# A change to a kernel

A Trainium2 kernel in Tile. Each change is traced through the code before it is run; then its result is given, and at the end why.

## The inputs

From the reference program:

~~~python
D_MODEL = 1024
BATCH = 1
SEQ = 512
DEPTH = 2
CTX_LEN = 256
GRID_W = 64
EPS = 1e-6
N_MOD = 9
D_FF = 2816
FNET_GROUPS = 4
FNET_GROUP_DIM = 128
FNET_DIM = FNET_GROUPS * FNET_GROUP_DIM
NA_HEADS = 8
NA_HEAD_DIM = 64
NA_DIM = NA_HEADS * NA_HEAD_DIM
NA_KH = 8
NA_KW = 16
AB_IN_DIM = FNET_DIM + 3 * NA_DIM
AB_OUT_DIM = FNET_DIM + NA_DIM
MLA_HEADS = 8
MLA_NOPE = 128
MLA_ROPE = 64
MLA_V = 128
MLA_Q_RANK = 384
MLA_KV_RANK = 128
MLA_IN_DIM = MLA_Q_RANK + MLA_KV_RANK + MLA_ROPE
ROPE_BASE = 10000.0
Q_BLOCK = 128
N_EVEN = (DEPTH + 1) // 2
N_ODD = DEPTH // 2
kernel_name = "hybrid_fnet_natten_mla_macaron_dit"
_drawn_inputs = setup_inputs
def setup_inputs(seed: int = 0) -> dict:
    key = jax.random.key(seed)
    ks = jax.random.split(key, 24)
    f32 = jnp.float32
    def nrm(k, shape, std):
        return jax.random.normal(k, shape, f32) * std
    return {
        "x": nrm(ks[0], (BATCH, SEQ, D_MODEL), 1.0),
        "c": nrm(ks[1], (BATCH, D_MODEL), 1.0),
        "ctx": nrm(ks[2], (BATCH, CTX_LEN, D_MODEL), 1.0),
        "c_ctx": nrm(ks[3], (D_MODEL,), 1.0),
        "ada_w": nrm(ks[4], (DEPTH, D_MODEL, N_MOD * D_MODEL), 0.5 * D_MODEL ** -0.5),
        "ada_b": nrm(ks[5], (DEPTH, N_MOD * D_MODEL), 0.02),
        "norm_g": 1.0 + nrm(ks[6], (DEPTH, 3, D_MODEL), 0.02),
        "ffn_w_gate": nrm(ks[7], (DEPTH, 2, D_MODEL, D_FF), D_MODEL ** -0.5),
        "ffn_w_up": nrm(ks[8], (DEPTH, 2, D_MODEL, D_FF), D_MODEL ** -0.5),
        "ffn_w_down": nrm(ks[9], (DEPTH, 2, D_FF, D_MODEL), D_FF ** -0.5),
        "ab_w_in": nrm(ks[10], (N_EVEN, D_MODEL, AB_IN_DIM), D_MODEL ** -0.5),
        "ab_rpb": nrm(ks[11], (N_EVEN, NA_HEADS, 2 * NA_KH - 1, 2 * NA_KW - 1), 0.1),
        "ab_w_out": nrm(ks[12], (N_EVEN, AB_OUT_DIM, D_MODEL), AB_OUT_DIM ** -0.5),
        "mla_w_in": nrm(ks[13], (N_ODD, D_MODEL, MLA_IN_DIM), D_MODEL ** -0.5),
        "mla_g_q": 1.0 + nrm(ks[14], (N_ODD, MLA_Q_RANK), 0.02),
        "mla_g_kv": 1.0 + nrm(ks[15], (N_ODD, MLA_KV_RANK), 0.02),
        "mla_w_uq": nrm(ks[16], (N_ODD, MLA_Q_RANK, MLA_HEADS * (MLA_NOPE + MLA_ROPE)), MLA_Q_RANK ** -0.5),
        "mla_w_uk": nrm(ks[17], (N_ODD, MLA_KV_RANK, MLA_HEADS * MLA_NOPE), MLA_KV_RANK ** -0.5),
        "mla_w_uv": nrm(ks[18], (N_ODD, MLA_KV_RANK, MLA_HEADS * MLA_V), MLA_KV_RANK ** -0.5),
        "mla_w_o": nrm(ks[19], (N_ODD, MLA_HEADS * MLA_V, D_MODEL), (MLA_HEADS * MLA_V) ** -0.5),
        "final_g": 1.0 + nrm(ks[20], (D_MODEL,), 0.02),
    }
def setup_inputs(seed=0):
    import zlib
    import numpy as np
    out = dict(_drawn_inputs(seed))
    spreads = {}
    factors = {'ctx': 2.76,
     'norm_g': 8.0,
     'ab_rpb': 8.0,
     'mla_g_q': 8.0,
     'mla_g_kv': 8.0,
     'final_g': 2.956}
    for name, (base, spread) in spreads.items():
        noise = np.random.default_rng([zlib.crc32(name.encode()), seed]).standard_normal(out[name].shape)
        drawn = base * np.exp(spread * noise) if base else spread * noise
        out[name] = __import__('jax').numpy.asarray(drawn.astype(out[name].dtype))
    for name, factor in factors.items():
        out[name] = (out[name] * factor).astype(out[name].dtype)
    return out
~~~

## The kernel

This version passes the check below. Parts that the changes do not touch are left out, as marked.

~~~python
from contextlib import ExitStack, contextmanager
import numpy as np
import concourse.bass as bass
import concourse.tile as tile
from concourse import mybir
from concourse.masks import make_identity
F32 = mybir.dt.float32
F32R = mybir.dt.float32r
AF = mybir.ActivationFunctionType
ALU = mybir.AluOpType
AX = mybir.AxisListType
P = 128
D = 1024
KD = D // P
SEQ = 512
CTX = 256
T = SEQ + CTX
FF = 2816
NF = FF // P
EPS = 1e-6
NEG = -1e30
LAT = (0, SEQ, 0)
CTXG = (SEQ, CTX, 1)
BOTH = (LAT, CTXG)
HALVES = ((0, 256, 0), (256, 256, 0))
NH = 260
NC = 130
def _program(tc, A, stages=None):
    nc = tc.nc
    es = ExitStack()
    PS = bass.MemoryType.PSUM
    def pool(name, bufs, stack=es, **kw):
        return stack.enter_context(tc.tile_pool(name=name, bufs=bufs, **kw))
# ... lines 34 to 40 left out
    def psum_scope(**tags):
        with ExitStack() as st:
            old = dict(psum)
            for tag, bufs in tags.items():
                psum[tag] = pool("ps_" + tag, bufs, st, space=PS)
            yield
            psum.clear()
            psum.update(old)
    def bgt():
        return psum["bg"].tile([P, 1024], F32, name="bg")
    def smt(tag="sm"):
        return psum[tag].tile([P, 512], F32, name=tag)
    ident = const.tile([P, P], F32, name="ident")
    make_identity(nc, ident)
    ones = const.tile([P, P], F32, name="ones")
    nc.vector.memset(ones, 1.0)
    eps = const.tile([P, 1], F32, name="eps")
    nc.vector.memset(eps, EPS)
    def cload(name, shape):
        t = const.tile(shape, F32, name="c_" + name)
        nc.scalar.dma_start(t, A[name])
        return t
# ... lines 63 to 68 left out
    sc = const.tile([P, KD, 2], F32, name="sc")
    nc.scalar.activation(sc, cond, AF.Silu)
    def make_sel(p):
        sel = p.tile([P, KD, 4, 32], F32R, name="sel")
        nc.vector.memset(sel.bitcast(F32), 0.0)
        for q in range(4):
            nc.scalar.copy(sel[:, :, q, 0:2], sc)
            nc.vector.tensor_tensor(sel[:, :, q, 2:4], sc, sel[:, :, q, 0:2].bitcast(F32), op=ALU.subtract)
        return sel
    onesel = const.tile([P, 2, 4, 32], F32R, name="onesel")
# ... lines 79 to 82 left out
    for k in range(KD):
        xk.append(const.tile([P, T], F32, name=f"x{k}"))
    def xload(k, g):
        sl = slice(g[0], g[0] + g[1])
        nc.sync.dma_start(xk[k][:, sl], A["xT"][k][:, sl])
    mod = [[const.tile([P, KD, 2], F32, name=f"mod{l}_{m}") for m in range(9)] for l in range(2)]
    amul = [[const.tile([P, KD, 2], F32, name=f"am{l}_{j}") for j in range(3)] for l in range(2)]
    def split(hi, lo, src, eng=None):
        nc.scalar.copy(hi, src)
        (eng or nc.vector).tensor_tensor(lo, src, hi.bitcast(F32), op=ALU.subtract)
    def wsplit(src, cols=512):
        hi = wp.tile([P, 512], F32R, name="whi")
        lo = wp.tile([P, 512], F32R, name="wlo")
        split(hi[:, :cols], lo[:, :cols], src)
        return hi, lo
    def wraw(src, ring=None):
        w = (ring or w32p).tile([P, 512], F32, name="w32")
        w = w[:, :src.shape[-1]]
        nc.sync.dma_start(w, src)
        return w
    def wload(src, ring=None):
        cols = src.shape[-1]
        out = []
        for c in range(0, cols, 512):
            n = min(512, cols - c)
            out.append(wsplit(wraw(src[:, c:c + n], ring), n))
        return out
    def wcols(w, c0, n=P):
        t, o = divmod(c0, 512)
        return [z[:, o:o + n] for z in w[t]]
    def mod_done(l, m):
        j, kind = divmod(m, 3)
        if kind == 1:
            nc.vector.scalar_tensor_tensor(amul[l][j], mod[l][m], 1.0, ng[:, 3 * l + j],
                                           op0=ALU.add, op1=ALU.mult)
        if kind == 2 and j != 1:
            nc.vector.tensor_scalar(mod[l][m], mod[l][m], 0.5, None, op0=ALU.mult)
    def mod_spread(l, m, ps, ncol, tpool, half=None):
        cols = 1024 if half is None else 512
        k0 = 4 * (half or 0)
        ks = slice(k0, k0 + cols // P)
        t = tpool.tile([P, cols], F32, name="gt", bufs=1)
# ... lines 125 to 135 left out
    def gemv_first(sel, tpool, ring):
        for m in (1, 0):
            ps = bgt()
            for k in range(KD):
                w = wload(A["ada_w"][0, k * P:(k + 1) * P, m * D:(m + 1) * D], ring=ring)
                xload(k, LAT if m == 1 else CTXG)
                st_ = sel[:, k].rearrange("p a b -> p (a b)")
                for half in range(2):
                    c = slice(half * 512, (half + 1) * 512)
                    nc.tensor.matmul(ps[:, c], st_, w[half][0], start=(k == 0), stop=False)
                    nc.tensor.matmul(ps[:, c], st_, w[half][1], start=False, stop=(k == KD - 1))
            mod_spread(0, m, ps, 4, tpool)
    def graw(src, p):
        w = p.tile([P, 512], F32, name="gw", bufs=2)
        nc.sync.dma_start(w, src)
        return w
    def gemv(l, m, acc_pool):
        for half in range(2):
            cols = slice(m * D + half * 512, m * D + (half + 1) * 512)
            acc = [acc_pool.tile([P, 512], F32, name=f"gacc{v}", bufs=1) for v in range(2)]
            for k in range(KD):
                w = graw(A["ada_w"][l, k * P:(k + 1) * P, cols], acc_pool)
                for v in range(2):
                    if k == 0:
                        nc.vector.tensor_scalar(acc[v], w, sc[:, k, v:v + 1], None, op0=ALU.mult)
                    else:
                        nc.vector.scalar_tensor_tensor(acc[v], w, sc[:, k, v:v + 1], acc[v],
                                                       op0=ALU.mult, op1=ALU.add)
                if k < KD - 1:
                    yield
            ps = smt("nr")
            for v in range(2):
                hi, lo = wsplit(acc[v])
                st_ = onesel[:, v].rearrange("p a b -> p (a b)")
                nc.tensor.matmul(ps, st_, hi, start=(v == 0), stop=False)
                nc.tensor.matmul(ps, st_, lo, start=False, stop=(v == 1))
            mod_spread(l, m, ps, 2, acc_pool, half)
            yield
    def gemv_pe(l, m, acc_pool, sel):
        for half in range(2):
            cols = slice(m * D + half * 512, m * D + (half + 1) * 512)
            ps = smt("nr")
            for k in range(KD):
                hi, lo = wsplit(graw(A["ada_w"][l, k * P:(k + 1) * P, cols], acc_pool))
                st_ = sel[:, k].rearrange("p a b -> p (a b)")
                nc.tensor.matmul(ps, st_, hi, start=(k == 0), stop=False)
                nc.tensor.matmul(ps, st_, lo, start=False, stop=(k == KD - 1))
                if k < KD - 1:
                    yield
            mod_spread(l, m, ps, 4, acc_pool, half)
            yield
    def rms_rows(srcs, n, dim, np_, adder=None, tag="sm"):
        adder = adder or nc.vector
        acc = np_.tile([P, 512], F32, name="acc", bufs=2)
        for i, s in enumerate(srcs):
            if i == 0:
                nc.scalar.activation(acc[:, :n], s, AF.Square)
            else:
                sq = np_.tile([P, 512], F32, name="sq", bufs=2)
# ... lines 195 to 200 left out
        st = tiny.tile([P, 12], F32, name="st")
# ... lines 202 to 209 left out
        dg = np_.tile([P, 512], F32, name="dg", bufs=1)
# ... lines 211 to 215 left out
    def norm(l, j, groups, hh, hl, np_):
        a = amul[l][j]
        sh = mod[l][3 * j]
        def one(t0, n, v, tag):
            with tc.high_priority(offset=400):
                pb = rms_rows([xk[k][:, t0:t0 + n] for k in range(KD)], n, D, np_, nc.gpsimd, tag)
            for k in range(KD):
                s = slice(t0, t0 + n)
                tmp = np_.tile([P, 512], F32, name="tmp", bufs=2)
                nc.vector.scalar_tensor_tensor(tmp[:, :n], xk[k][:, s], a[:, k, v:v + 1], pb[:, :n],
                                               op0=ALU.mult, op1=ALU.mult)
                hi, lo = hx(hh, k, t0, n), hx(hl, k, t0, n)
                nc.scalar.activation(hi, tmp[:, :n], AF.Identity, bias=sh[:, k, v:v + 1])
                nc.vector.scalar_tensor_tensor(lo, tmp[:, :n], sh[:, k, v:v + 1], hi.bitcast(F32),
                                               op0=ALU.add, op1=ALU.subtract)
        for i, (t0, n, v) in enumerate(groups):
            one(t0, n, v, "sm" if i else "nr")
    def mm3(out, whi, wlo, xhi, xlo, first=True, last=True, more=False):
        nc.tensor.matmul(out, whi, xhi, start=first, stop=False, skip_group_check=more)
        nc.tensor.matmul(out, whi, xlo, start=False, stop=False, skip_group_check=more)
        nc.tensor.matmul(out, wlo, xhi, start=False, stop=last, skip_group_check=more)
    def proj(outs, wts, hh, hl, groups, group_major=False):
        both = list(zip(outs, wts))
        if group_major:
            order = [(k, groups[0], b) for k in range(KD) for b in both]
            order += [(k, g, b) for g in groups[1:] for b in both for k in range(KD)]
        else:
            order = [(k, g, b) for k in range(KD) for g in groups for b in both]
        for k, (t0, n, v), (ps, w) in order:
            mm3(ps[:, t0:t0 + n], *wcols(w, k * P), hx(hh, k, t0, n), hx(hl, k, t0, n),
                k == 0, k == KD - 1)
    def down(acts, wts, gate, groups, ds=range(KD)):
        na = len(acts)
        for d in ds:
            pd = [smt() for _ in groups]
            for p, (t0, n, v) in zip(pd, groups):
                s = slice(t0, t0 + n)
                for i in range(na):
                    mm3(p[:, :n], *wcols(wts[i], d * P), acts[i][0][:, s], acts[i][1][:, s],
                        i == 0, i == na - 1)
                nc.vector.scalar_tensor_tensor(xk[d][:, s], p[:, :n], gate[:, d, v:v + 1], xk[d][:, s],
                                               op0=ALU.mult, op1=ALU.add)
    def hpool(stack):
        hp = [pool(f"hp{g}", 1, stack) for g in range(2)]
        out = []
        for z in "hl":
            out.append([[hp[g].tile([P, n], F32R, name=f"h{z}{g}{k}") for k in range(KD)]
                        for g, n in enumerate((SEQ, CTX))])
        return out
    def hx(h, k, t0, n):
        return h[0][k][:, t0:t0 + n] if t0 < SEQ else h[1][k][:, t0 - SEQ:t0 - SEQ + n]
    def wnorm(l, j, groups, nh, hp, cp, np_):
        a = amul[l][j]
        sh = mod[l][3 * j]
        B = {nm: ([hp.tile([P, nh], F32R, name=f"{nm}h{k}") for k in range(4)], [None] * 4)
             for nm in ("B11", "B21", "B22", "T1", "T2", "T3", "T4")}
        raw = {}
        def stage(name, k, kk, c0, c1, t0, v, pb, o=0):
            if (name, k) not in raw:
                raw[name, k] = (cp.tile([P, nh], F32, name="c") if name == "B21" else
                                hp.tile([P, nh], F32, name=f"r{name}{k}"))
            dst = raw[name, k][:, o:o + c1 - c0]
            nc.vector.scalar_tensor_tensor(dst, xk[kk][:, c0:c1], a[:, kk, v:v + 1], pb[:, c0 - t0:c1 - t0],
                                           op0=ALU.mult, op1=ALU.mult)
            nc.scalar.activation(dst, dst, AF.Identity, bias=sh[:, kk, v:v + 1])
        def block(name, k, src, home=None):
            tag = f"r{home}{k}" if home else f"{name}l{k}"
            B[name][1][k] = hp.tile([P, nh], F32R, name=f"{name}l{k}", tag=tag)
            split(B[name][0][k], B[name][1][k], raw[src, k])
        def sub(eng, k, dst, x, y):
            eng.tensor_tensor(raw[dst, k], raw[x, k], raw[y, k], op=ALU.subtract)
        def rms(t0, n, v, tag):
            with tc.high_priority(offset=400):
                return rms_rows([xk[k][:, t0:t0 + n] for k in range(KD)], n, D, np_, nc.gpsimd, tag)
        (t0, n, v), (t1, n1, v1) = groups
        pb = rms(t0, n, v, "nr")
        for h, nm in enumerate(("B11", "B21")):
            for k in range(4):
                stage(nm, k, 4 * h + k, 0, nh, 0, v, pb)
                block(nm, k, nm)
        if n > nh:
            for h, nm in enumerate(("B12", "B22")):
                for k in range(4):
                    stage(nm, k, 4 * h + k, nh, n, 0, v, pb)
        pb = rms(t1, n1, v1, "sm")
        for k in range(4):
            stage("B12", k, k, t1, t1 + n1, t1, v1, pb, t1 - nh)
            stage("B22", k, 4 + k, t1, t1 + n1, t1, v1, pb, t1 - nh)
            block("B22", k, "B22")
            sub(nc.vector, k, "B11", "B12", "B11")
            sub(nc.gpsimd, k, "B12", "B22", "B12")
            sub(nc.vector, k, "B22", "B22", "B11")
            block("T1", k, "B11")
        for k in range(4):
            sub(nc.gpsimd, k, "B21", "B21", "B22")
        for k in range(4):
            block("T2", k, "B22", "B11")
        for k in range(4):
            block("T3", k, "B12", "B22")
        for k in range(4):
            block("T4", k, "B21", "B12")
        return B
    def ffn(l, s, groups, parts, mods=(), first=False):
        n_all = sum(g[1] for g in groups)
        nh = n_all // 2
        np2 = NF // 2
        wi = 2 * l + s
        gate = mod[l][6 * s + 2]
        halves = (slice(0, nh), slice(nh, 2 * nh))
        with ExitStack() as st:
            if first:
                with ExitStack() as s0:
                    gemv_first(make_sel(pool("selp", 1, s0)), pool("g0", 1, s0), pool("ring", 14, s0))
            ap = pool("ap", 4, st, side="right")
            hp = pool("hp", 1, st)
            sp = pool("sp", 2, st)
            cp = pool("cp", 8, st)
            with ExitStack() as s0:
                B = wnorm(l, 2 * s, parts, nh, hp, cp, pool("np", 1, s0, side="right"))
            gs = ExitStack()
            if first:
                sel = make_sel(pool("selp", 1, gs, side="right"))
            gp = [pool("gp", 1, gs, side="right")]
            acts = {}
            def steps():
                if first:
                    yield from gemv_pe(l, 2, gp[0], sel)
                    gs.close()
                    gp[0] = pool("gp", 1, gs, side="right")
                for (l_, m_) in mods:
                    yield from gemv(l_, m_, gp[0])
            pump = steps()
            total = 2 * KD * (len(mods) + first)
            rate = total / (14.0 * (np2 - 2))
            done = [0.0]
            live = []
            def tick(n=1.0):
                if not live:
                    return
                done[0] += n * rate
                while done[0] >= 1:
                    next(pump, None)
                    done[0] -= 1
            class Mat:
                def __init__(self, kind, j, mate=None):
                    self.kind, self.j, self.mate = kind, j, mate
                    a11, a12 = self.load(0)
                    self.src = {1: a11, 2: a12, 3: a12, 6: a11}
                    self.xy = bgt()
                    self.X, self.Y = self.xy[:, 0:nh], self.xy[:, 512:512 + nh]
                    self.c, self.val, self.did = {}, {}, set()
                def load(self, i):
                    src = A["ffn_gu"][wi, self.kind, 2 * self.j + i]
                    return [wraw(src[:, t * 512:(t + 1) * 512]) for t in range(2)]
                def sums(self):
                    a21, a22 = self.load(1)
                    s1 = sp.tile([P, 512], F32, name="s")
                    nc.gpsimd.tensor_tensor(s1, a21, a22, op=ALU.add)
                    nc.gpsimd.tensor_tensor(a21, self.src[1], a21, op=ALU.subtract)
                    self.src.update({4: a22, 5: s1, 7: a21})
                def ctile(self):
                    return cp.tile([P, nh], F32, name="c")
                def product(self, p):
                    if p == 5:
                        self.sums()
                    w = [wsplit(self.src[p])]
                    if p == 5:
                        nc.gpsimd.tensor_tensor(self.src[6], self.src[5], self.src[6], op=ALU.subtract)
                    if {2, 5} <= self.did | {p} and p in (2, 5):
                        nc.gpsimd.tensor_tensor(self.src[3], self.src[3], self.src[6], op=ALU.subtract)
                    if p == 2:
                        self.Z = smt()[:, 0:nh]
                    out = {1: self.X, 5: self.Y, 2: self.Z if p == 2 else None, 6: self.X, 3: self.Y,
                           7: self.X, 4: self.X}[p]
                    hh, hl = B[{1: "B11", 2: "B21", 3: "B22", 4: "T4", 5: "T1", 6: "T2", 7: "T3"}[p]]
                    for k in range(4):
                        mm3(out, *wcols(w, k * P), hh[k], hl[k], k == 0 and p in (1, 2, 5), k == 3, p in (3, 4, 6, 7))
                    self.did.add(p)
                    if p in (1, 5, 6):
                        self.c[p] = self.ctile()
                        nc.scalar.copy(self.c[p], out)
                    if p == 2:
                        self.combine(0, 1, self.Z)
                    if p in (3, 6) and {3, 6} <= self.did:
                        self.combine(1, 6, self.Y)
                    if p == 7:
                        self.combine(3, 5, self.X)
                    if p == 4:
                        self.ready(2, self.X)
                    tick()
                def combine(self, q, p, ps):
                    nc.vector.tensor_tensor(self.c[p], ps, self.c[p], op=ALU.add)
                    self.ready(q, self.c[p])
                def ready(self, q, v):
                    if self.kind == 0:
                        g = v if q != 2 else self.ctile()
                        nc.scalar.activation(g, v, AF.Silu)
                        self.val[q] = g
                        return
                    i = 2 * self.j + q // 2
                    if i not in acts:
                        acts[i] = (ap.tile([P, T], F32R, name="ah"), ap.tile([P, T], F32R, name="al"))
                    ah, al = [t[:, halves[q % 2]] for t in acts[i]]
                    a32 = self.mate.val[q]
                    nc.vector.tensor_tensor(a32, a32, v, op=ALU.mult)
                    split(ah, al, a32)
            def dw(fs):
                out = [[] for _ in fs]
                for t in range(2):
                    for o, i in zip(out, fs):
                        o.append(wsplit(wraw(A["ffn_d"][wi, i][:, t * 512:(t + 1) * 512])))
                return out
            def D_(fs):
                down([acts[i] for i in fs], dw(fs), gate, groups)
                for i in fs:
                    del acts[i]
            g = Mat(0, 0)
            u = Mat(1, 0, g)
            for ps in ((1, 2), (5, 6, 3), (7,), (4,)):
                for m in (g, u):
                    for p in ps:
                        m.product(p)
            prev = None
            live.append(1)
            for j in range(1, np2):
                g = Mat(0, j)
                g.product(1)
                if prev:
                    prev.product(4)
                g.product(5)
                for p in (2, 6, 3, 7):
                    g.product(p)
                u = Mat(1, j, g)
                u.product(1)
                g.product(4)
                if j % 2 == 0 and j < np2 - 1:
                    D_(range(2 * j - 4, 2 * j))
                for p in (5, 2, 6, 3, 7):
                    u.product(p)
                prev = u
            for _ in pump:
                pass
            gs.close()
            fs = list(range(2 * (np2 - 3), NF))
            D_(fs[:2])
            u.product(4)
            ws = dw(fs[2:])
            for g_ in parts:
                down([acts[i] for i in fs[2:]], ws, gate, (g_,))
    def fnet():
        dq = [[dram.tile([P, T], F32, name=f"dq{c}_{i}") for i in range(2)] for c in range(4)]
        dk = [[dram.tile([P, T], F32, name=f"dk{c}_{i}") for i in range(2)] for c in range(4)]
        st = ExitStack()
        ap = pool("ap", 4, st, side="right")
        vst = ExitStack()
        a_acts = []
        with ExitStack() as s1:
            np_ = pool("np", 1, s1)
            hh, hl = hpool(s1)
            norm(0, 1, BOTH, hh, hl, np_)
            with ExitStack() as s2:
                tb = pool("tb", 1, s2)
                ft = pool("ft", 1, s2)
                qp = pool("qp", 1, s2)
                cdh = tb.tile([P, 256], F32R, name="cdh")
                cdl = tb.tile([P, 256], F32R, name="cdl")
                cnh = tb.tile([P, 4, 2, NH], F32R, name="cnh")
                cnl = tb.tile([P, 4, 2, NH], F32R, name="cnl")
                cch = tb.tile([P, 2, 2, NC], F32R, name="cch")
                ccl = tb.tile([P, 2, 2, NC], F32R, name="ccl")
                def tload(hi, lo, src):
                    cols = src.shape[-1]
                    for c in range(0, cols, 416):
                        z = slice(c, min(c + 416, cols))
                        split(hi[:, z], lo[:, z], wraw(src[:, z]), nc.gpsimd)
                def tables():
                    tload(cdh, cdl, A["t_cd"])
                    tload(cnh.rearrange("p t a b -> p (t a b)"), cnl.rearrange("p t a b -> p (t a b)"), A["t_cn"])
                    tload(cch.rearrange("p t a b -> p (t a b)"), ccl.rearrange("p t a b -> p (t a b)"), A["t_cc"])
                def project(cs, group_major=False):
                    w = [wload(A["ab_in"][c]) for c in cs]
                    p = [bgt() for _ in cs]
                    proj(p, w, hh, hl, BOTH, group_major)
                    return p
                def qk(c, which, pq=None):
                    if pq is None:
                        pq, = project([4 + 4 * which + c])
                    qh = qp.tile([P, T], F32R, name="qh")
                    ql = qp.tile([P, T], F32R, name="ql")
                    if which == 0:
                        nc.scalar.activation(qh, pq[:, :T], AF.Copy, scale=0.125)
                        nc.vector.scalar_tensor_tensor(ql, pq[:, :T], 0.125, qh.bitcast(F32),
                                                       op0=ALU.mult, op1=ALU.subtract)
                        for i, t in enumerate((qh, ql)):
                            tb_ = t.bitcast(F32)
                            nc.gpsimd.dma_start(dq[c][i][:, 0:384], tb_[:, 64:448])
                            nc.gpsimd.dma_start(dq[c][i][:, 384:448], tb_[:, 0:64])
                            nc.gpsimd.dma_start(dq[c][i][:, 448:768], tb_[:, 448:768])
                    else:
                        split(qh, ql, pq[:, :T])
                        for i, t in enumerate((qh, ql)):
                            nc.gpsimd.dma_start(dk[c][i], t.bitcast(F32))
                def fourier(pu):
                    uh = ft.tile([P, T], F32R, name="uh")
                    ul = ft.tile([P, T], F32R, name="ul")
                    split(uh, ul, pu[:, :T])
                    ah = ap.tile([P, T], F32R, name="ah")
                    al = ap.tile([P, T], F32R, name="al")
                    for (base, nt, ch, cl, m, half) in ((0, 4, cnh, cnl, NH, 260), (SEQ, 2, cch, ccl, NC, 129)):
                        abh = ft.tile([P, 1024], F32R, name="abh")
                        abl = ft.tile([P, 1024], F32R, name="abl")
                        for t2 in range(nt // 2):
                            pab = smt()
                            for i in range(2):
                                tt = 2 * t2 + i
                                ts_ = slice(base + tt * P, base + (tt + 1) * P)
                                mm3(pab[:, i * 256:(i + 1) * 256], uh[:, ts_], ul[:, ts_], cdh, cdl)
                            o = slice(t2 * 512, (t2 + 1) * 512)
                            split(abh[:, o], abl[:, o], pab)
                        pq = [smt() for _ in range(2)]
                        for z in (1, 0):
                            for tt in range(nt):
                                cs = slice(tt * 256 + z * P, tt * 256 + (z + 1) * P)
                                mm3(pq[z][:, 0:m], abh[:, cs], abl[:, cs], ch[:, tt, z, :], cl[:, tt, z, :],
                                    tt == 0, tt == nt - 1)
                        qs = np_.tile([P, 512], F32, name="tmp", bufs=2)
                        nc.scalar.copy(qs[:, :m], pq[1][:, 0:m])
                        n = nt * P
                        a32 = np_.tile([P, 512], F32, name="sq", bufs=2)
                        nc.vector.tensor_tensor(a32[:, 0:half], pq[0][:, 0:half], qs[:, 0:half], op=ALU.subtract)
                        rv = slice(259, 7, -1) if base == 0 else slice(127, 0, -1)
                        nc.vector.tensor_tensor(a32[:, half:n], pq[0][:, rv], qs[:, rv], op=ALU.add)
                        split(ah[:, base:base + n], al[:, base:base + n], a32[:, :n])
                    a_acts.append((ah, al))
                for g in range(4):
                    pq = None
                    if g == 0:
                        pu, pq = project([0, 4], True)
                        tables()
                    else:
                        pu, = project([g])
                    fourier(pu)
                    qk(g, 0, pq)
                    qk(g, 1)
            vp = pool("vp", 1, vst, side="right")
            V = vp.tile([P, 6, 8, P], F32R, name="V")
            for half in range(2):
                wv = [wload(A["ab_v"][half, kk]) for kk in range(2)]
                for tp2 in range(3):
                    pv = smt()
                    for e in range(2):
                        tt = 2 * tp2 + e
                        for k in range(KD):
                            mm3(pv[:, e * 256:(e + 1) * 256], hx(hh, k, tt * P, P), hx(hl, k, tt * P, P),
                                *wcols(wv[k // 4], (k % 4) * 256, 256), k == 0, k == KD - 1)
                    for e in range(2):
                        tt = 2 * tp2 + e
                        src = pv[:, e * 256:(e + 1) * 256].rearrange("p (h d) -> p h d", d=64)
                        hs = slice(4 * half, 4 * half + 4)
                        split(V[:, tt, hs, 0:64], V[:, tt, hs, 64:128], src)
        return st, ap, a_acts, vst, V, dq, dk
    def na(state):
        st, ap, a_acts, vst, V, dq, dk = state
        gate = mod[0][5]
        with ExitStack() as s3:
            kp = pool("kp", 3, s3)
            np2 = pool("np2", 3, s3)
            pp = pool("pp", 2, s3)
            op = pool("op", 1, s3)
            lo_h, hi_h = slice(0, 64), slice(64, 128)
            def stacks(c, e):
                hs = slice(64 * e, 64 * e + 64)
                q = kp.tile([P, T], F32R, name="qs")
                qb = q.bitcast(F32)
                nc.sync.dma_start(qb[hs], dq[c][0][hs])
                nc.sync.dma_start(qb[hi_h if e == 0 else lo_h], dq[c][1][hs])
                kt = kp.tile([P, T], F32R, name="kd")
                kb = kt.bitcast(F32)
                nc.sync.dma_start(kb[lo_h], dk[c][0][hs])
                nc.sync.dma_start(kb[hi_h], dk[c][0][hs])
                return q, kt
            def head(h, qs, qr, kd, kl, dst, o32):
                bt = np2.tile([P, 2, 256], F32, name="bt", bufs=2)
                nc.sync.dma_start(bt, A["na_bias"][h])
                pTh = pp.tile([P, 4, 512], F32R, name="pTh")
                pTl = pp.tile([P, 4, 512], F32R, name="pTl")
                kdc = kd[:, 0:SEQ].rearrange("p (c b) -> p c b", b=P)
                klc = kl[:, 0:SEQ].rearrange("p (c b) -> p c b", b=P)
                for b in range(4):
                    cs = slice(b, b + 2) if b < 3 else slice(0, 4, 3)
                    bs = slice(b * P, (b + 1) * P)
                    ps = smt("ss")
# ... lines 608 to 611 left out
                    s = np2.tile([P, 256], F32, name="s")
                    bias = bt[:, 0 if b < 3 else 1, :]
                    if b == 1:
                        nc.vector.tensor_tensor(s.rearrange("p (a b) -> p a b", b=P)[:, ::-1, :],
                                                ps[:, 0:256].rearrange("p (a b) -> p a b", b=P),
                                                bias.rearrange("p (a b) -> p a b", b=P), op=ALU.add)
                    else:
                        nc.vector.tensor_tensor(s, ps[:, 0:256], bias, op=ALU.add)
                    t = tiny.tile([P, 8], F32, name="t8")
# ... lines 621 to 623 left out
                    p = np2.tile([P, 512], F32, name="p")
# ... lines 625 to 629 left out
                    dg = np2.tile([P, P], F32, name="dg")
# ... lines 631 to 642 left out
                t = tiny.tile([P, 8], F32, name="t8")
                nc.vector.tensor_reduce(t[:, 0:2], ps.rearrange("p (b k) -> p b k", b=2), op=ALU.max, axis=AX.X,
                                        negate=True)
                p = np2.tile([P, 512], F32, name="p")
# ... lines 647 to 652 left out
                for b in range(2):
                    dg = np2.tile([P, P], F32, name="dg")
# ... lines 655 to 658 left out
                ch = pp.tile([P, 512], F32R, name="ch", bufs=1)
                cl = pp.tile([P, 512], F32R, name="cl", bufs=1)
# ... lines 661 to 664 left out
                for pt_ in (pTh, pTl):
                    ptv = pt_.rearrange("p s (a b) -> p s a b", b=P)
                    seq.append((pov[:, 0:4:3, :], V[:, 0, h, :], ptv[:, 0, 0:4:3, :]))
                    seq.append((po[:, 0:256], V[:, 1, h, :], pt_[:, 1, 0:256]))
                    seq.append((po[:, 128:384], V[:, 2, h, :], pt_[:, 0, 128:384]))
                    seq.append((po[:, 256:512], V[:, 3, h, :], pt_[:, 1, 256:512]))
                for i, (o, lh, rh) in enumerate(seq):
                    nc.tensor.matmul(o, lh, rh, start=(i == 0), stop=(i == len(seq) - 1))
                ot = op.tile([P, 512], F32, name="ot")
                nc.scalar.copy(ot[dst], po[64:128, :])
# ... lines 675 to 677 left out
                for c in range(2):
                    for i, pt_ in enumerate((ch, cl)):
                        nc.tensor.matmul(po[:, 0:256], V[:, 4 + c, h, :], pt_[:, c * 256:(c + 1) * 256],
                                         start=(c == 0 and i == 0), stop=(c == 1 and i == 1))
                ot = op.tile([P, 512], F32, name="ot")
                nc.scalar.copy(ot[dst, 0:256], po[64:128, 0:256])
                nc.vector.tensor_tensor(o32[dst, SEQ:T], po[0:64, 0:256], ot[dst, 0:256], op=ALU.add)
            def na_pair(c):
                kl = kp.tile([P, T], F32R, name="kl", bufs=2)
                o32 = op.tile([P, T], F32, name="o32")
                for e in range(2):
                    q, kt = stacks(c, e)
                    if e == 0:
                        nc.sync.dma_start(kl.bitcast(F32), dk[c][1])
                    hs = slice(64 * e, 64 * e + 64)
                    head(2 * c + e, q, hs, kt, kl, hs, o32)
                return o32
            def oact(o32):
                ah = ap.tile([P, T], F32R, name="ah")
                al = ap.tile([P, T], F32R, name="al")
                split(ah, al, o32)
                return ah, al
            def dwt(f0):
                return [wload(A["ab_out"][f0 + i]) for i in range(2)]
            o = na_pair(0)
            down(a_acts[0:2], dwt(0), gate, BOTH)
            b0 = oact(o)
            o = na_pair(1)
            down(a_acts[2:4], dwt(2), gate, BOTH)
            b1 = oact(o)
            b2 = oact(na_pair(2))
            o = na_pair(3)
            w01 = dwt(4)
            down([b0, b1], w01, gate, (LAT,))
            b3 = oact(o)
            w23 = dwt(6)
            down([b2, b3], w23, gate, (LAT,))
            down([b0, b1], w01, gate, (CTXG,))
            down([b2, b3], w23, gate, (CTXG,))
        vst.close()
        st.close()
    def mla():
        gate = mod[1][5]
        scale = 192.0 ** -0.5
        lo_h, hi_h = slice(0, 64), slice(64, 128)
        with ExitStack() as st:
            ap = pool("ap", 3, st, side="right")
            cp = pool("cp", 1, st, side="right")
            kvh = cp.tile([P, T], F32R, name="kvh")
            kvl = cp.tile([P, T], F32R, name="kvl")
            krh = cp.tile([P, T], F32R, name="krh")
            krl = cp.tile([P, T], F32R, name="krl")
            cth = cp.tile([P, 6, P], F32R, name="cth")
            ctl = cp.tile([P, 6, P], F32R, name="ctl")
            sq_ = ExitStack()
            rp_ = pool("rcp", 1, sq_, side="right")
            cqh = [rp_.tile([P, SEQ], F32R, name=f"cqh{i}") for i in range(3)]
            cql = [rp_.tile([P, SEQ], F32R, name=f"cql{i}") for i in range(3)]
            cos = rp_.tile([P, SEQ], F32, name="cos")
            sin = rp_.tile([P, SEQ], F32, name="sin")
            nc.scalar.dma_start(cos, A["t_cos"])
            nc.scalar.dma_start(sin, A["t_sin"])
            def rope(dst, src, tp):
                shf = tp.tile([P, SEQ], F32, name="shf", bufs=1)
                nc.vector.stream_shuffle(shf, src, [*range(16, 32), *range(16)])
                nc.vector.tensor_tensor(shf, shf, sin, op=ALU.mult)
                nc.vector.tensor_tensor(dst, src, cos, op=ALU.mult)
                nc.vector.tensor_tensor(dst, dst, shf, op=ALU.add)
            with ExitStack() as s1:
# ... lines 747 to 750 left out
                def zproj(cs, grps):
                    w = [wload(A["mla_in"][c]) for c in cs]
                    p = [bgt() for _ in cs]
                    proj(p, w, hh, hl, grps)
                    return p
                p = zproj([0, 1], (LAT,))
                zq = [zp.tile([P, SEQ], F32, name=f"zq{i}") for i in range(3)]
# ... lines 758 to 761 left out
                for i in range(3):
                    tmp = np_.tile([P, 512], F32, name="tmp", bufs=2)
# ... lines 764 to 766 left out
                kv32 = zp.tile([P, T], F32, name="kv32")
                nc.scalar.copy(kv32, pkv[:, :T])
                pr, = zproj([4], BOTH)
                zr = zp.tile([P, T], F32, name="zr")
# ... lines 771 to 777 left out
                kr32 = zp.tile([P, SEQ], F32, name="kr32")
# ... lines 779 to 789 left out
            with ExitStack() as s2:
                qp = pool("qp", 1, s2)
                def queries(c):
# ... lines 793 to 800 left out
                    qnh = qp.tile([P, 1024], F32R, name="qnh")
                    qnl = qp.tile([P, 1024], F32R, name="qnl")
# ... lines 803 to 808 left out
                    zr_ = qp.tile([P, SEQ], F32, name="zr_")
                    nc.scalar.copy(zr_, pr_)
                    r32 = qp.tile([P, SEQ], F32, name="r32")
                    rope(r32, zr_, qp)
                    qre = qa.tile([P, SEQ], F32R, name=f"qre{c}")
                    qro = qa.tile([P, SEQ], F32R, name=f"qro{c}")
# ... lines 815 to 818 left out
                    qph = qa.tile([P, 1024], F32R, name=f"qph{c}")
                    qpl = qa.tile([P, 1024], F32R, name=f"qpl{c}")
                    for e in range(2):
# ... lines 822 to 824 left out
                        split(qph[:, es_], qpl[:, es_], pqp)
                    qall.append((qph, qpl, qre, qro))
                for c in range(4):
                    queries(c)
            sq_.close()
            pp = pool("pp", 2, st)
            def attend(c):
                w = wraw(A["mla_ukv"][c][:, 256:512])
                uvh = up.tile([P, 256], F32R, name="uvh")
                uvl = up.tile([P, 256], F32R, name="uvl")
# ... lines 835 to 837 left out
                for e in range(2):
                    qr = hi_h if e else lo_h
                    qs = qro if e else qre
                    ah = ap.tile([P, SEQ], F32R, name="ah")
                    al = ap.tile([P, SEQ], F32R, name="al")
                    for hb in range(2):
                        pTh = pp.tile([P, 6, 256], F32R, name="pTh")
                        pTl = pp.tile([P, 6, 256], F32R, name="pTl")
                        for b2 in range(2):
# ... lines 847 to 859 left out
                            t = tiny.tile([P, 8], F32, name="t8")
                            nc.vector.tensor_reduce(t[:, 0:1], ps[:, :T], op=ALU.max, axis=AX.X)
                            nc.vector.tensor_scalar(t[:, 1:2], t[:, 0:1], -scale, None, op0=ALU.mult)
                            p = bp.tile([P, T], F32, name="p")
# ... lines 864 to 866 left out
                            dg = bp.tile([P, P], F32, name="dg")
# ... lines 868 to 879 left out
                        oh = bp.tile([P, 256], F32R, name="oh")
                        ol = bp.tile([P, 256], F32R, name="ol")
# ... lines 882 to 886 left out
                        split(ah[:, hs], al[:, hs], pv[:, 0:256])
                    out.append((ah, al))
                return out
            for c in range(4):
                acts = attend(c)
                wts = [wload(A["mla_o"][2 * c + i]) for i in range(2)]
                if c < 3:
                    down(acts, wts, gate, (LAT,))
                else:
                    for hv in HALVES:
                        down(acts, wts, gate, (hv,))
    def final():
        with ExitStack() as st:
            np_ = pool("np", 1, st)
            fp = pool("fp", 4, st)
            for (t0, n, v) in HALVES:
                sl = slice(t0, t0 + n)
                pb = rms_rows([xk[k][:, sl] for k in range(KD)], n, D, np_, nc.gpsimd, "sm" if t0 else "nr")
                for k in range(KD):
                    o = fp.tile([P, 512], F32, name="o")
                    nc.vector.scalar_tensor_tensor(o[:, :n], xk[k][:, sl], fg[:, k:k + 1], pb[:, :n],
                                                   op0=ALU.mult, op1=ALU.mult)
                    nc.sync.dma_start(A["out"][k][:, sl], o[:, :n])
    if stages and stages[0] != "f0":
        for k in range(KD):
            xload(k, LAT)
# ... lines 913 to 922 left out
    with psum_scope(**main):
        if "f0" in todo:
            ffn(0, 0, BOTH, BOTH, [(0, m) for m in range(3, 9)], first=True)
        if "m0" in todo:
            state = fnet()
# ... lines 928 to 941 left out
def _perm(a):
    return a.reshape(8, 64, -1).transpose(1, 0, 2).reshape(512, -1)
# ... lines 944 to 970 left out
def _na_bias(rpb):
# ... lines 972 to 974 left out
    for tb in range(2):
        if tb == 0:
            qc = 8 + i // 8
            kc = ki // 8
            start = qc - 8
        else:
            qc = np.where(i < 64, i // 8, 56 + (i - 64) // 8)
            kc = np.where(ki < 128, ki // 8, 48 + (ki - 128) // 8)
# ... lines 983 to 989 left out
def _colunits(w):
    r, c = w.shape
    return w.reshape(r // P, P, c // P, P).transpose(2, 1, 0, 3).reshape(c // P, P, r)
def _layout(i):
    A = {}
# ... lines 995 to 1006 left out
    A["ffn_gu"] = np.stack([np.stack([_colunits(f[n][l, s]) for n in ("ffn_w_gate", "ffn_w_up")])
                            for l in range(2) for s in range(2)])
    A["ffn_d"] = f["ffn_w_down"].reshape(4, NF, P, D)
    w = f["ab_w_in"][0]
    A["ab_in"] = _colunits(w[:, :1536])
# ... lines 1012 to 1027 left out
def kernel(**inputs):
    import concourse.bacc as bacc
    from concourse.bass_utils import run_bass_kernel_spmd
    arrays = _layout(inputs)
    nc = bacc.Bacc("TRN2", target_bir_lowering=False, num_devices=1)
    A = {n: nc.dram_tensor("in_" + n, a.shape, F32, kind="ExternalInput").ap() for n, a in arrays.items()}
    A["out"] = nc.dram_tensor("out", (KD, P, SEQ), F32, kind="ExternalOutput").ap()
    with tile.TileContext(nc) as tc:
        _program(tc, A)
    r = run_bass_kernel_spmd(nc, [{"in_" + n: a for n, a in arrays.items()}], core_ids=[0])
    o = r.results[0]["out"].reshape(D, SEQ).T.reshape(64, 8, D).transpose(1, 0, 2).reshape(1, SEQ, D)
    return np.ascontiguousarray(o)
~~~

## The check

Each version is built for the chip and then run in the instruction-level simulator with its race detector on. The run must end, and the outputs must be finite and agree with the reference within bounds. A version can fail by a data race, a semaphore race, a deadlock, NaN or inf, wrong values, a read of memory that it has not written, or a refusal by the build. The simulator fills memory that was never written with NaN and refuses most reads of bytes that still belong to an earlier tile. Tile gives a tile its slot at its first write; tiles of one tag take their slots in the order in which the code first writes them, while other ready work may be reordered; a deadlock over slots is found when the kernel is built.

## Change 1, to the kernel above

~~~diff
--- before.py
+++ after.py
@@ -345,14 +345,13 @@
                 for (l_, m_) in mods:
                     yield from gemv(l_, m_, gp[0])
             pump = steps()
-            total = 2 * KD * (len(mods) + first)
-            rate = total / (14.0 * (np2 - 2))
+            rate = 2 * KD * len(mods) / (14.0 * (np2 - 1 - first))
             done = [0.0]
             live = []
-            def tick(n=1.0):
+            def tick(j):
                 if not live:
                     return
-                done[0] += n * rate
+                done[0] += 2 * KD / 13.0 if first and j == 1 else rate
                 while done[0] >= 1:
                     next(pump, None)
                     done[0] -= 1
@@ -402,7 +401,8 @@
                         self.combine(3, 5, self.X)
                     if p == 4:
                         self.ready(2, self.X)
-                    tick()
+                    tick(self.j)
+                    dstep(2 if first and self.j == 2 else 1)
                 def combine(self, q, p, ps):
                     nc.vector.tensor_tensor(self.c[p], ps, self.c[p], op=ALU.add)
                     self.ready(q, self.c[p])
@@ -425,10 +425,21 @@
                     for o, i in zip(out, fs):
                         o.append(wsplit(wraw(A["ffn_d"][wi, i][:, t * 512:(t + 1) * 512])))
                 return out
-            def D_(fs):
-                down([acts[i] for i in fs], dw(fs), gate, groups)
+            def dsteps(fs):
+                ws = [[] for _ in fs]
+                for t in range(2):
+                    for w, i in zip(ws, fs):
+                        w.append(wsplit(wraw(A["ffn_d"][wi, i][:, t * 512:(t + 1) * 512])))
+                    for d in range(4 * t, 4 * t + 4):
+                        down([acts[i] for i in fs], ws, gate, groups, (d,))
+                        yield
                 for i in fs:
                     del acts[i]
+            queue = []
+            def dstep(n):
+                for _ in range(n):
+                    while queue and next(queue[0], 0) == 0:
+                        queue.pop(0)
             g = Mat(0, 0)
             u = Mat(1, 0, g)
             for ps in ((1, 2), (5, 6, 3), (7,), (4,)):
@@ -438,6 +449,9 @@
             prev = None
             live.append(1)
             for j in range(1, np2):
+                if j < np2 - 1 and not (first and j == 1):
+                    for i in ((0, 1) if first and j == 2 else (j - 1,)):
+                        queue.append(dsteps((2 * i, 2 * i + 1)))
                 g = Mat(0, j)
                 g.product(1)
                 if prev:
@@ -448,20 +462,20 @@
                 u = Mat(1, j, g)
                 u.product(1)
                 g.product(4)
-                if j % 2 == 0 and j < np2 - 1:
-                    D_(range(2 * j - 4, 2 * j))
                 for p in (5, 2, 6, 3, 7):
                     u.product(p)
                 prev = u
             for _ in pump:
                 pass
             gs.close()
-            fs = list(range(2 * (np2 - 3), NF))
-            D_(fs[:2])
+            fs = range(2 * (np2 - 2), NF)
+            ws = dw(fs[:2])
+            down([acts[i] for i in fs[:2]], ws[:2], gate, parts[:1], range(0, 4))
             u.product(4)
-            ws = dw(fs[2:])
-            for g_ in parts:
-                down([acts[i] for i in fs[2:]], ws, gate, (g_,))
+            down([acts[i] for i in fs[:2]], ws[:2], gate, parts[:1], range(4, 8))
+            ws += dw(fs[2:])
+            down([acts[i] for i in fs[2:]], ws[2:], gate, parts[:1])
+            down([acts[i] for i in fs], ws, gate, parts[1:])
     def fnet():
         dq = [[dram.tile([P, T], F32, name=f"dq{c}_{i}") for i in range(2)] for c in range(4)]
         dk = [[dram.tile([P, T], F32, name=f"dk{c}_{i}") for i in range(2)] for c in range(4)]
~~~

### Trace

1. The hunks, in order.
 - `rate`, `tick(j)`: the pump rate of the modulation generator. On `first`, 16/13 per product while `self.j == 1`.
 - `product`: ends with `tick(self.j)` and then `dstep(2 if first and self.j == 2 else 1)`.
 - `D_` becomes the generator `dsteps`: weights in tags `whi`/`wlo` and `w32`, PSUM `sm`, reads of `acts`, updates of `xk`. `queue` and `dstep` drain it.
 - Loop top: `queue.append(dsteps(...))` goes before `g = Mat(0, j)`.
 - The `D_` call after `g.product(4)` is removed.
 - Tail: `fs = range(2 * (np2 - 2), NF)`, with the `down` calls split around `u.product(4)`.

2. Does the gate of the first FFN exist before the first `down`? With `first`, `gemv_pe` yields 8 times per half, 16 in all, and `mod_spread` for half 1 comes before the 16th yield. In trip j=1 the products with `self.j == 1` are g: 1, 5, 2, 6, 3, 7, 4 and u: 1, 5, 2, 6, 3, 7, which is 13. `prev` is None there. 13 × 16/13 = 16, perhaps 15.999 by rounding. At j=2, `g.product(1)` calls `tick` before `dstep` and adds 96/126 = 0.76, so the 16th `next` is traced before the first `down`. The body of `mod_spread` is partly left out; the printed order closes the question.

3. Are all 22 feature blocks covered exactly once? With `np2 = 11` and `first`: j=2 queues (0,1) and (2,3), j=3 queues (4,5), and so on to j=9 with (16,17). Without `first`, j=1 queues (0,1) and j=9 again (16,17). The tail takes `range(18, 22)`. Coverage is complete. A generator yields None eight times, `next(queue[0], 0) == 0` holds only on exhaustion, and the ninth call deletes the acts and pops. No step is skipped.

4. Do the `ah`/`al` slots suffice (`ap = pool("ap", 4, ...)`)? Acts 0 to 3 fill four. At j=2 with `first`, the calls before `u.product(2)` are g1 2, prev4 1, then g5, g2, g6, g3, g7, u1, g4, u5 at 2 each, 19 in all. The two generators need 16 steps and a 17th call to end, so act 4 finds its slot's last reader already traced. In a later trip a pair needs 8 steps, and 9 products precede `u.product(5)`, so the pair is done before `u.product(2)` makes the next act. That closes this one.

5. Who writes the act halves, and when? `ready` maps q to act `2 * self.j + q // 2` and half `halves[q % 2]`. For the u matrix, p=2 gives q=0, p=3 or 6 gives q=1, p=7 gives q=3 and p=4 gives q=2. Act `2j+1` therefore gets half 1 from `u.product(7)` and half 0 only from `u.product(4)`. With both groups `n_all` is 768 and `nh` 384, so half 0 is columns 0 to 383.

6. Is `u.product(4)` traced before the queued `down` that reads its half? It is called as `prev.product(4)` in the next trip, after `g.product(1)`. That `g.product(1)` itself ends with a `dstep`. At j=2 with `first`:
 - The queue front is (0,1), made complete by the block before the loop, which ends with `(4,)`.
 - Two steps of (0,1) run, then `prev.product(4)` finishes act 3.
 - (2,3) starts only after eight steps. This trip is sound.

7. Trip j=3 of the same FFN. By step 4 the queue is empty at the end of j=2. The loop top appends `dsteps((4, 5))`. `g = Mat(0, 3)`, `g.product(1)`, and `dstep(1)` because `self.j` is 3. That runs step d=0:
 - `down([acts[i] for i in fs], ws, gate, groups, (d,))` with acts 4 and 5.
 - For LAT the slice is 0:512, and `mm3` takes `acts[i][0][:, s]` and `acts[i][1][:, s]` as moving operands.
 - Act 5 exists, because `u.product(7)` of j=2 reached `combine(3, 5, self.X)`, which wrote columns 384 to 767.
 - Columns 0 to 383 of act 5 are written by `split(ah, al, a32)` in `ready(2, ...)`, inside `prev.product(4)`, which is the next call.

 So the matmuls are traced before the write. Tile follows the order of the code, so the later write is made to wait for the read, and no scheduling can put the write first.

8. What do those bytes hold? Act 5 is the sixth tile of tags `ah` and `al` in a pool of four, so its slot earlier belonged to one of acts 0 to 3. Its first write covered half 1 only. Columns 0 to 383 are an earlier act's bytes, never written under the new tile. The simulator refuses such a read. Had the slot been fresh, the bytes would be the NaN fill.

9. Could the front still be occupied at that moment and delay the read? With `first` at j=2 there are 13 products × 2 + 1 = 27 calls against 17 needed. Without `first`, trip j=1 gives 14 calls against 9 needed, so (2,3) starts at `g.product(1)` of j=2 and reads act 3 in the same unfinished state. Middle and last queued trips (j=6, j=9) repeat it with acts 11 and 17. Only d=0 is affected in each.

10. The tail, briefly. `fs[:2]` is 18 and 19; act 19 is finished by `prev.product(4)` at j=10. Acts 20 and 21 are read after `u.product(4)`, and its `dstep` finds an empty queue. `ws` has four entries of two pairs, eight live at the end, the same count as the earlier eight-pair tail. The bufs of `wp` and `w32p` are in lines left out.

11. New operands and engines: `down` keeps F32R SBUF operands into PSUM `sm` and a VectorE update with one PSUM input. The Trainium skill's PSUM page says a VectorE instruction may take at most one tensor from PSUM; `xk[d]` and the gate are in SBUF, so it holds. In `product`, Z is consumed by `combine` before `dstep` asks for `sm` slots.

12. Weighing. The race and slot questions close with the traced order. The certain fault is step 7: the first `down` step of each pair from j=3 on in the first FFN reads half 0 of the odd act before `prev.product(4)` writes it, on every schedule. The forecast is a refused read of bytes belonging to an earlier tile. NaN is the lesser alternative, and wrong values would come only without that refusal.

Verdict before the run: it reads memory that it has not written, or goes out of bounds (chance of passing: 4 in 100).

### Result

The version read memory that it had not written, or went out of bounds.

~~~text
RuntimeError: Attempt to read data for sbuf tensor ah_2138 (id: 477) accessed memory that's potentially conflicting with
  - ah_1011 (line 417, 
~~~

## Trying a fix

Step 7 found it: `ah_2138` (id 477) is the refused, partly written odd act; `ah_1011`, with line 417, is the earlier holder, and the message is cut there. The repair must queue each pair after `prev.product(4)`; moving the append covers both FFN modes.

~~~diff
--- before.py
+++ after.py
@@ -450,11 +450,11 @@
             live.append(1)
             for j in range(1, np2):
-                if j < np2 - 1 and not (first and j == 1):
-                    for i in ((0, 1) if first and j == 2 else (j - 1,)):
-                        queue.append(dsteps((2 * i, 2 * i + 1)))
                 g = Mat(0, j)
                 g.product(1)
                 if prev:
                     prev.product(4)
+                if j < np2 - 1 and not (first and j == 1):
+                    for i in ((0, 1) if first and j == 2 else (j - 1,)):
+                        queue.append(dsteps((2 * i, 2 * i + 1)))
                 g.product(5)
                 for p in (2, 6, 3, 7):
~~~

Both halves of the odd act are now written before its pair is queued. Eight products remain before `u.product(2)` first writes the next act: 8 steps for one pair, or 16 for the double trip, exactly enough. Each trip makes 12 or 24 calls against 9 or 17 needed, so the queue empties. The gate still precedes the first `down`. The shifted weight loads could meet a slot limit in left-out lines, but peak holdings stay below the original four-block `D_`. Chance of passing: 90 in 100.

The patched version passed the check.

The run confirms that order and space hold; it was not run on a chip. The patch cures the fault and keeps interleaving. "must queue each pair" is too strong: (0, 1) was complete at the loop top. On `first` its queue loses three calls of the drain, two in `g.product(1)` and one in `prev.product(4)`; otherwise it loses one. "exactly enough" is loose bookkeeping: act 4 waits only for a slot of (0, 1), eight steps. The message does not say which act `ah_2138` is; by the trace it is likely act 5. The slot-limit argument guessed at left-out bufs.

## Why change 1 failed

The deciding rule is code order: Tile derives dependencies from the traced accesses, so a write traced after a read is made to wait for that read and can never supply it.

The earlier kernel called `D_` after `g.product(4)`, hence after `prev.product(4)`, so the postponed half was always written before a `down` could read it.

A chip would multiply an earlier act's bytes into `xk` and give wrong values (not run).

The trace in hindsight. Step 7 decided it, with step 5 supplying the half that `u.product(4)` writes. Step 9 has a wrong count: "Without `first`, trip j=1 gives 14 calls". `prev` is None there, so `prev.product(4)` is skipped and 13 products run; 13 still exceeds 9, so its conclusion holds. The other counts recompute: 13 ticks of 16/13, 96/126, 19 calls against 17, 27 calls at j=2. Step 2 rested partly on the left-out body of `mod_spread`, and step 10 left the bufs of `wp` and `w32p` open; the pass of the patched version settles both as far as the check goes. No second fault showed.

To carry over. When a deferred consumer is queued to run inside other calls, find for each of its reads the first draining call that can reach it, counting the work queued ahead of it. Check that the part of the tile read there, here the half written by a product postponed to the next trip, has been written in code order before that read.
